# A change to a kernel

A Trainium2 kernel in raw Bass. Each change is traced through the code before it is run; then its result is given, and at the end why.

## The inputs

From the reference program:

~~~python
D_MODEL = 1024
BATCH = 1
SEQ = 512
DEPTH = 1
N_HEADS = 8
N_KV_HEADS = 2
HEAD_DIM = 64
GQA_GROUP = N_HEADS // N_KV_HEADS
ATTN_DIM = N_HEADS * HEAD_DIM
KV_DIM = N_KV_HEADS * HEAD_DIM
WINDOW = 128
ATTN_BLOCK = 128
ROT_DIM = HEAD_DIM // 4
ROPE_THETA = 500000.0
CONV_DIM = D_MODEL // 2
CONV_WIDTH = 3
SPLIT_SIZES = (ATTN_DIM, KV_DIM, KV_DIM, CONV_DIM, CONV_DIM, CONV_DIM, D_MODEL, D_MODEL)
PROJ_WIDTH = sum(SPLIT_SIZES)
SPLIT_POINTS = tuple(int(v) for v in np.cumsum(SPLIT_SIZES)[:-1])
N_GROUPS = 4
EXPERTS_PER_GROUP = 8
N_EXPERTS = N_GROUPS * EXPERTS_PER_GROUP
TOP_K = 2
D_FF_EXPERT = D_MODEL // 4
MOE_BLOCK = 128
NORM_EPS = 1e-6
MASK_VALUE = -1e30
DEPTH_2 = 2
ROPE_DIM = HEAD_DIM // 4
Q_BLOCK = 128
D_FF = 4 * D_MODEL
A_HEADS = 8
A_NOPE = HEAD_DIM - ROPE_DIM
A_KV_RANK = 256
IDX_HEADS = 8
IDX_DIM = 64
TOPK_MAX = 256
B_HEADS = 8
C_HEADS = 16
C_KV_GROUPS = 2
C_HPG = C_HEADS // C_KV_GROUPS
CMP_LEN = 32
CMP_STRIDE = 16
CMP_HIDDEN = 2 * HEAD_DIM
def setup_inputs(seed=0):
    out = dict(first_inputs(seed))
    for name, value in second_inputs(seed + 1).items():
        if name != "x":
            out[name + "_2"] = value
    return out
def setup_inputs(seed=0):
    import zlib
    import numpy as np
    out = dict(_drawn_inputs(seed))
    spreads = {}
    factors = {'q_norm_g': 6.533,
     'k_norm_g': 6.849,
     'attn_sink': 8.0,
     'b_router_group': 7.468,
     'b_router_expert': 4.617,
     'attn_norm_2': 3.842,
     'a_kv_norm_2': 8.0,
     'a_kidx_norm_2': 6.146,
     'c_b_gate_2': 18.426,
     'c_pe_k_2': 134.875,
     'c_pe_v_2': 188.552,
     'final_norm_2': 22.824,
     'mlp_norm_2': 4.717}
    for name, (base, spread) in spreads.items():
        noise = np.random.default_rng([zlib.crc32(name.encode()), seed]).standard_normal(out[name].shape)
        drawn = base * np.exp(spread * noise) if base else spread * noise
        out[name] = __import__('jax').numpy.asarray(drawn.astype(out[name].dtype))
    for name, factor in factors.items():
        out[name] = (out[name] * factor).astype(out[name].dtype)
    return out
~~~

## The kernel

This version passes the check below. Parts that the changes do not touch are left out, as marked.

~~~python
import concourse.bass as bass
from concourse import mybir
from concourse.alu_op_type import AluOpType as ALU
from contextlib import ExitStack
import numpy as np
F32 = mybir.dt.float32
F32R = mybir.dt.float32r
I32 = mybir.dt.int32
ACT = mybir.ActivationFunctionType
X = mybir.AxisListType.X
P = 128
T = 512
NT = T // P
D = 1024
KD = D // P
HD = 64
ROT = 8
EPS = 1e-6
NEG = -1e30
SCALE = HD ** -0.5
E = 32
G = 4
# ... lines 23 to 28 stand in the diff
F = 4096
NF = F // P
N_CMP = 31
CMP_LEN, CMP_STRIDE = 32, 16
CMP_TURN, CMP_FIRST, CMP_SECOND = 6, 16, 40
QUAD, WIDE = 4, 66
KEEP = 128
RING = 3
BIG = 18952
SLOT = 4096
# ... lines 39 to 84 left out
def mlp_steps():
    steps, job = [], 0
    order = [("up", 0)]
    for e in range(1, EIGHTHS):
        order += [("up", e), ("down", e - 1)]
    for kind, e in order + [("down", EIGHTHS - 1)]:
        steps.append((kind, e, job))
        job += UP_JOBS if kind == "up" else DOWN_JOBS
# ... lines 93 to 95 left out
JOBS, WIDTH = {}, {}
_at = 0
for _n, _w in (("vec", 1),
               ("norm0", KD), ("kv", NT), ("q", 2 * NT), ("cc", 4), ("cx", 4), ("cb", 4), ("ga", KD),
               ("gc0", 4), ("turn_q", 6), ("gc1", 4), ("turn_o0", 4), ("merge", 2 * KD), ("wo", 3 * NT), ("tail1", NT + KD),
               ("ranks", 1), ("table", 1), ("moe", 5 * PAIRS),
# ... lines 102 to 107 left out
    JOBS[_n], WIDTH[_n] = _at, _w
    _at += _w
TAIL = {"wo": 1, "ao": 3, "mlp0": 4, "no": 5}
SPLIT_NORMS = (3, 4, 5)
def job(stage, i):
    n = i - WIDTH[stage]
    return JOBS[stage] + i if n < 0 else JOBS[f"tail{TAIL[stage]}"] + (0, 1, 2, 5)[n]
# ... lines 115 to 120 left out
def split_pieces():
    pieces = []
    def stage(chunk, k, cuts, name, first, per):
        for n, (c0, c1) in enumerate(cuts):
            pieces.append((chunk, k, c0, c1, job(name, first + per * (n + 1) - 1), start))
# ... lines 126 to 132 left out
    for n in range(4):
        for c, chunk in enumerate(("cp", "ap")):
            pieces.append((chunk, 4, 2 * P * n, 2 * P * (n + 1), job("merge", 4 * n + 2 + c), start))
    start = len(pieces)
    for c in range(2):
        stage(f"wo{c}", KD, halves, "wo", 2 * NT * c, NT)
# ... lines 139 to 141 left out
    for l, name in enumerate(("ao", "no")):
# ... lines 143 to 145 left out
        for kind, e, first in MLP_STEPS:
            if kind == "up":
                stage(f"up{l}{e}", KD, halves, f"mlp{l}", first, 2)
            else:
                stage(f"down{l}{e}", UP_JOBS, ((0, 512), (512, 1024)), f"mlp{l}", first, NT)
# ... lines 151 to 176 left out
def moe_job(b, what):
    return MOE_JOBS[what, b]
def weight_plan(w):
# ... lines 180 to 184 left out
    def whole(name, src, last=None):
# ... lines 186 to 207 left out
    def mlp(l):
        down = kview(w["mlp_w2_2"][l])
# ... lines 210 to 225 left out
def build(nc, w, out):
    ctx = ExitStack()
    with ctx:
# ... lines 229 to 236 left out
        def sem(name):
            return ctx.enter_context(nc.semaphore(name))
# ... lines 239 to 241 left out
        hT = sb("hT", [P, KD, T])
        tok = sb("tok", [P, NT, D])
        ring = sb("ring", [P, RING, SLOT])
        big = sb("big", [P, BIG])
        scr = sb("scr", [P, 7, T])
# ... lines 247 to 254 left out
        psS = [ctx.enter_context(nc.psum_tensor(f"psS{i}", [P, 512], F32)) for i in range(2)]
# ... lines 256 to 264 left out
        earlier = cst("before")
# ... lines 266 to 285 left out
        merged_whole = tok.rearrange("p t d -> p (t d)").rearrange("p (m n) -> p m n", m=KD)
        moe_parts = (("logit", 144), ("w1", 512), ("w2", 512), ("w3", 512), ("oh1", 128), ("oh2", 128), ("asg", 128),
                    ("rank", 128), ("cnt", 32), ("spill", 32), ("incl", 32), ("obase", 32), ("s", 256), ("xg", 2048),
                    ("xT", 2048), ("sg", 512), ("hid", 512), ("hidT", 512), ("y", 2048), ("picked", NT * D), ("down", 4096))
        a2 = carve(moe_parts)
        a3_parts = (("bv", NT * 8 * WIDE), ("bqT", 2048), ("bkT", 2048), ("aqT", 2048), ("kiT", 512), ("krT", 512),
                    ("ckvT", 1024), ("wb", 64), ("sel", 1152), ("kh", 2048), ("vh", NT * 8 * WIDE),
                    ("ncum", 512), ("sp", 96))
        a3 = carve(a3_parts)
        a4 = carve((("keys", 4096), ("part", 1024), ("win", 3072), ("queries", 4096), ("kv", NT * 776), ("gate", 192),
                    ("kc", 64), ("vcBD", 256), ("hid", 512), ("cmpst", 64), ("cmpout", 512)))
        hT_hi = over("hT_hi", [P, KD, T], "hT", 0)
# ... lines 298 to 300 left out
        hid_hi = [over(f"hid_hi{i}", [P, UP_JOBS, T], *at) for i, at in enumerate((("tok", 0), ("big", 12288)))]
        hid_lo = [over(f"hid_lo{i}", [P, UP_JOBS, T], *at) for i, at in enumerate((("tok", 2048), ("big", 14336)))]
        a1_gc = sum(n for _, n in a1_parts[:-1])
        hT_hi_early = over("hT_hi_early", [P, KD, T], "big", a1_gc)
        hT_lo_early = over("hT_lo_early", [P, KD, T], "tok", 0)
        conv_hi, conv_lo = (over(name, [P, 4, T], "hT", at) for name, at in (("conv_hi", 0), ("conv_lo", 4 * T)))
        attn_hi = over("attn_hi", [P, 4, T], "big", 0)
        attn_lo = over("attn_lo", [P, 4, T], "scr", 0)
# ... lines 309 to 314 left out
        nsa_q = [over("nsa_q0", [P, 8, T], "hT", 0), over("nsa_q1", [P, 8, T], "big", 8192)]
# ... lines 316 to 321 left out
        ring_lo = [over(f"ring_lo{i}", [P, SLOT], "ring", SLOT * i) for i in range(RING)]
        q_w_hi = [over(f"q_w_hi{i}", [P, 2048], "big", a1_gc - 4096 + 2048 * i) for i in range(2)]
        early_hi = [over(f"early_hi{i}", [P, KD * P], *at) for i, at in enumerate((("scr", 5 * T), ("big", BIG - KD * P)))]
# ... lines 325 to 328 left out
        proj_ready = sem("proj_ready")
# ... lines 330 to 368 left out
        rows_stored = sem("rows_stored")
        gathered = [sem(f"gathered{i}") for i in range(2)]
        gu_ready = sem("gu_ready")
        gu_taken = sem("gu_taken")
# ... lines 373 to 375 left out
        spill_arrived = sem("spill_arrived")
# ... lines 377 to 381 left out
        spill_part = sem("spill_part")
        spill_hidden = sem("spill_hidden")
# ... lines 384 to 388 left out
        picked = [sem(f"picked{i}") for i in range(NT)]
# ... lines 390 to 398 left out
        stored = sem("stored")
        second_in_hi = sem("second_in_hi")
        second_in_lo = sem("second_in_lo")
        conv_in_hi = sem("conv_in_hi")
        conv_in_lo = sem("conv_in_lo")
        attn_in_hi = sem("attn_in_hi")
        attn_in_lo = sem("attn_in_lo")
# ... lines 406 to 413 stand in the diff
        cmp_zeroed = sem("cmp_zeroed")
        dve_chain = sem("dve_chain")
        act_chain = sem("act_chain")
        block = ctx.enter_context(nc.Block())
        items, groups, ending = [], [], {}
        def tok_part(t, h):
            return tok[:, t, h * HD:(h + QUAD) * HD].rearrange("p (j d) -> p j d", d=HD)
        def close_group(**what):
# ... lines 422 to 430 left out
            groups.append(dict(kind=kind, first=first, end=len(items), quad=quads + 1, part=parts + 1, add=adds + 1,
                               **what))
        band, causal = cst("band"), cst("causal")
        for g in range(2):
            for t in range(NT):
                lo, hi = max(0, t - 1), min(NT - 1, t + 1)
                n = (hi - lo + 1) * P
                for j in range(4):
                    items.append(dict(kind="band", head=4 * g + j, t=t, n=n, blocks=list(range(lo, hi + 1)),
                                      mask=band[:, (lo - t + 1) * P:(lo - t + 1) * P + n],
                                      scores=[(band_q[:, 4 * g + j, t * P:(t + 1) * P],
                                               band_k[:, g, part, lo * P:lo * P + n]) for part in range(2)],
# ... lines 443 to 460 left out
        for h in range(8):
# ... lines 462 to 468 left out
            close_group(to=tok[:, :, (8 + h) * HD:(9 + h) * HD], adds=False)
        for h in range(8):
# ... lines 471 to 477 left out
            close_group(to=tok[:, :, h * HD:(h + 1) * HD], adds=False)
# ... lines 479 to 485 left out
        part_out = a4["part"][:, 0:QUAD * HD].rearrange("p (j d) -> p j d", d=HD)
# ... lines 487 to 493 left out
        def pair_group(c, g, branch, t):
            n = (t + 1) * P
            for j in range(4 * c, 4 * c + 4):
                items.append(dict(kind="pair", head=8 * g + j, t=t, n=n, blocks=list(range(t + 1)), mask=cmask(t),
                                  scores=[(query(j, g)[:, t * P:(t + 1) * P], nsa_k[:, branch, g, part, 0:n])
                                          for part in range(2)],
# ... lines 500 to 505 left out
        def cmp_group(c, t):
# ... lines 507 to 509 left out
            heads = tok[:, t, :].rearrange("p (g j d) -> p g j d", g=2, d=HD)[:, :, 4 * c:4 * c + 4, :]
# ... lines 511 to 520 left out
        S, PR, PT = ([scr[:, i, :] for i in at] for at in ((0, 1), (2, 3, 4), (5, 6)))
# ... lines 522 to 531 left out
        xg = a2["xg"].rearrange("p (b n) -> p b n", b=2)
        xT = a2["xT"].rearrange("p (b k n) -> p b k n", b=2, k=KD)
        hot_row = a2["xg"][:, 0:2 * NT * P].rearrange("p (c n) -> p c n", c=2 * NT)
        hot_block = a2["xT"][:, 0:2 * NT * NB].rearrange("p (c n) -> p c n", c=2 * NT)
        sg = a2["sg"].rearrange("p (b n) -> p b n", b=2)
        ehid = a2["hid"].rearrange("p (b n) -> p b n", b=2)
        ehidT = a2["hidT"].rearrange("p (b n) -> p b n", b=2)
        ey = a2["y"].rearrange("p (b n) -> p b n", b=2)
        at_oh = sum(n for _, n in moe_parts[:[k for k, _ in moe_parts].index("oh1")])
        at = sum(n for _, n in moe_parts[:[k for k, _ in moe_parts].index("xg")])
        rows_of = [a2["picked"].rearrange("p (t n) -> p t n", t=NT),
                   big[:, at:at + NT * D].rearrange("p (t n) -> p t n", t=NT)]
        krd = scr[:, 2, :].rearrange("p (t n) -> p t n", t=NT)
        kid = scr[:, 3, :].rearrange("p (t n) -> p t n", t=NT)
        wuk = a3["aqT"][:, 0:1024].rearrange("p (m h d) -> p m h d", m=2, h=8)
        asg = a2["asg"].rearrange("p (t n) -> p t n", t=NT)
        gexp, pexp = a2["w1"][:, 32:48], a2["s"][:, 24:28]
        sp_terms = a3["sp"][:, 64:96].rearrange("p (t n) -> p t n", t=NT)
        def sp_part(k):
            return a3["sp"][:, 32 * k:32 * k + 32]
# ... lines 552 to 586 left out
        in_ring = [n for n in names if n != "experts"]
        slot_of = {n: i % RING for i, n in enumerate(in_ring)}
        gu_slot = [experts_at % RING, (experts_at + 1) % RING]
        dn_slot = (experts_at + 2) % RING
        arrived_at, total = {}, [0] * RING
        for name, pieces, _ in plan:
            if name != "experts":
                total[slot_of[name]] += 16 * len(pieces)
# ... lines 595 to 604 stand in the diff
                return proj_ready, JOBS[name] + int(n) + 1
            if last:
                return proj_ready, job(*last) + 1
            return weight_lo, max(n for n, piece in enumerate(SPLIT) if piece[0] == name) + 1
        def product(eng, n, i=0):
            eng.wait_ge(proj_ready, i * 10 + (n + 1))
        def copied(eng, n, i=0):
            eng.wait_ge(proj_evacuated[n % 2], i * 5 + (n // 2 + 1))
# ... lines 613 to 617 left out
        def raw_piece(c):
            name, k, c0, c1, _, _ = SPLIT[c]
            words = [pieces[0][1] for n, pieces, _ in plan if n == name][0]
            return slot(name)[:, 0:words].rearrange("p (k n) -> p k n", k=k)[:, :, c0:c1]
        def part(parts, c):
# ... lines 623 to 636 left out
        def piece_used(eng, c):
            if c >= SPLIT[c][5] + 2:
                product(eng, SPLIT[c - 2][4])
        def turned_whole(t, half):
            return scr[:, (2 * t + half) % 6, :].rearrange("p (k n) -> p k n", k=4)
        def shifted(n, dst, copy, eng):
            product(eng, n)
            copy(dst[0:HD, :], bank(n)[0:HD, :])
            copy(dst[HD:P, 0:T - 1], bank(n)[HD:P, 1:T]).then_inc(proj_evacuated[n % 2], 1)
        def spilled(eng):
            eng.wait_ge(slots_ready, 2)
            return eng.value_load(spill_expert[0:1, 0:1], min_val=0, max_val=SPILL)
        @block.sync
        def _(sp):
# ... lines 651 to 695 stand in the diff
                    experts()
                    sp.wait_ge(picked[NT - 1], 32)
                    continue
                s = slot_of[name]
                if s in held:
                    sp.wait_ge(*held[s])
                for piece in pieces:
                    first, words, width, c0, c1, src = piece
                    dst = ring[:, s, first:first + words].rearrange("p (k n) -> p k n", n=width)[:, :, c0:c1]
                    sp.dma_start(dst, src).then_inc(w_arrived[s], 16)
                held[s] = last_use(name, last)
            for t in range(NT):
                sp.wait_ge(final_ready, t + 1)
                sp.dma_start(out[0][t * P:(t + 1) * P, :], tok[:, t, :]).then_inc(stored, 16)
            sp.wait_ge(stored, NT * 16)
        @block.gpsimd
        def _(pool):
            def split_weight(c):
                piece_used(pool, c)
                pool.wait_ge(weight_hi, c + 1)
                nc.gpsimd.tensor_tensor(part(w_lo, c), raw_piece(c), part(w_hi, c).bitcast(F32), ALU.subtract)\
# ... lines 717 to 722 left out
            product(pool, JOBS["gc1"] + 3)
# ... lines 724 to 733 left out
            pool.wait_ge(rows_stored, 16)
            for b in range(PAIRS):
                if b >= 2:
                    product(pool, moe_job(b - 2, "turn") + 1)
                pool.indirect_dma_start(xg[:, b % 2, :], None, rows_dram[:, :],
                                        bass.IndirectOffsetOnAxis(ap=slot_token[:, b:b + 1], axis=0))\
                    .then_inc(gathered[b % 2], 16)
            def fetch(outputs):
                for p in range(2):
                    pool.wait_ge(y_written[p], 16 * (PAIRS // 2))
                for t in range(NT):
                    for k in range(2):
                        c = k * NT + t
                        pool.indirect_dma_start(rows_of[k][:, t, :], None, outputs,
                                                bass.IndirectOffsetOnAxis(ap=yrow[:, c:c + 1], axis=0))\
                            .then_inc(picked[t], 16)
            with pool.If(spilled(pool) > 0):
                for j in range(SPILL):
                    pool.wait_ge(spill_free, j + 1)
                    pool.indirect_dma_start(xg[:, 0, :], None, rows_dram[:, :],
                                            bass.IndirectOffsetOnAxis(ap=slot_token[:, PAIRS + j:PAIRS + j + 1], axis=0))\
# ... lines 755 to 757 left out
            with pool.Else():
                fetch(y_dram[0:PAIRS * P, :])
            pool.wait_ge(combined, NT)
            nc.gpsimd.memset(wuk.rearrange("p m h d -> p (m h d)"), 0.0).then_inc(latent_zeroed, 1)
            nc.gpsimd.memset(scr[:, 2, :], 0.0).then_inc(latent_zeroed, 1)
# ... lines 763 to 772 left out
            product(pool, JOBS["bv"] + 2 * NT - 1)
# ... lines 774 to 787 left out
            product(pool, job("nq", WIDTH["nq"] - 1))
# ... lines 789 to 794 left out
        def _(pe):
# ... lines 796 to 802 left out
            def turn(n, sources, i=0):
# ... lines 804 to 807 left out
                ins.then_inc(proj_ready, 1)
            def token_major(stage, name, width, first=0, before_norm=None):
                need(name)
                s = slot(name)
                for t in range(NT):
                    o = begin(job(stage, first + t))
                    for k in range(KD):
                        ins = pe.matmul(o[:, 0:width], hT[:, k, t * P:(t + 1) * P], s[:, k * width:(k + 1) * width],
                                        start=(k == 0), stop=(k == KD - 1))
                    ins.then_inc(proj_ready, 1)
                    if before_norm:
                        tail(before_norm, t)
            def feature_major(first, name, some=range(4)):
                need(name)
                s = slot(name)
                for m in some:
# ... lines 824 to 827 left out
                    ins.then_inc(proj_ready, 1)
# ... lines 829 to 905 left out
            def turn_twice(n, sources):
# ... lines 907 to 912 left out
                ins.then_inc(proj_ready, 1)
            def split_product(n, width, terms):
# ... lines 915 to 920 left out
                ins.then_inc(proj_ready, 1)
            def piece(c):
                pe.wait_ge(weight_lo, c + 1)
                pe.wait_ge(weight_hi, c + 1)
                return part(w_hi, c), part(w_lo, c)
            def split_token_major(stage, chunk, first, low, before_norm=None, high=hT_hi):
                for half in range(2):
                    c = SPLIT_AT[chunk] + half
                    wh, wl = piece(c)
                    for t in range(NT):
                        split_product(job(stage, first + NT * half + t), wh.shape[2],
# ... lines 932 to 940 left out
            def out_projection(n, name):
                for k in range(KD):
                    turn(JOBS[f"turn_o{n}"] + k, [tok[:, t, k * P:(k + 1) * P] for t in range(NT)])
# ... lines 944 to 948 left out
            def mlp(l):
                stage = f"mlp{l}"
                for kind, e, first in MLP_STEPS:
                    for half in range(2):
                        wh, wl = piece(SPLIT_AT[f"{kind}{l}{e}"] + half)
                        if kind == "up":
                            for f in range(2):
                                split_product(job(stage, first + 2 * half + f), T,
                                              [(wh[:, k, f * P:(f + 1) * P], wl[:, k, f * P:(f + 1) * P],
                                                hT_hi[:, k, :], hT_lo[:, k, :]) for k in range(KD)])
                        else:
                            pe.wait_ge(hidden_lo, l * NF + (e + 1) * UP_JOBS)
                            pe.wait_ge(hidden_hi, l * NF + (e + 1) * UP_JOBS)
                            for t in range(NT):
                                split_product(job(stage, first + NT * half + t), 512,
# ... lines 964 to 993 left out
            for c in range(4):
                turn(JOBS["turn_o0"] + c, [tok[:, t, c * P:(c + 1) * P] for t in range(NT)])
# ... lines 996 to 1001 left out
            for m in range(KD):
                for c, (high, low) in enumerate(((conv_hi, conv_lo), (attn_hi, attn_lo))):
                    wh, wl = piece(SPLIT_AT["cp"] + 2 * (m // 2) + c)
                    cols = slice(m % 2 * P, (m % 2 + 1) * P)
                    split_product(JOBS["merge"] + 2 * m + c, T, [(wh[:, k, cols], wl[:, k, cols], high[:, k, :], low[:, k, :])
# ... lines 1007 to 1009 left out
            split_token_major("wo", "wo0", 0, merged_lo, high=merged_hi)
            split_token_major("wo", "wo1", 2 * NT, merged_lo, TAIL["wo"], merged_hi)
# ... lines 1012 to 1022 left out
            ins.then_inc(proj_ready, 1)
# ... lines 1024 to 1028 left out
            ins.then_inc(proj_ready, 1)
            def turn_rows(b):
                p = b % 2
                pe.wait_ge(gathered[p], (b // 2 + 1) * 16)
                for c in range(2):
                    turn(moe_job(b, "turn") + c, [xg[:, p, (4 * c + k) * P:(4 * c + k + 1) * P] for k in range(4)])
            def hidden(b):
                pe.wait_ge(gu_taken, b + 1)
                turn(moe_job(b, "hidden"), [ehid[:, b % 2, k * P:(k + 1) * P] for k in range(2)])
# ... lines 1038 to 1057 stand in the diff
                    pe.wait_ge(gu_taken, b - 1)
                for k in range(KD):
                    if k == KD // 2 and b + 1 < PAIRS:
                        turn_rows(b + 1)
# ... lines 1062 to 1068 stand in the diff
            turn_rows(0)
            for b in range(PAIRS):
                expert_pair(b)
            hidden(PAIRS - 1)
            down(PAIRS - 1)
            def spill_block(j):
                pe.wait_ge(spill_gathered, j * 16)
                for c in range(2):
                    for k in range(4):
                        ins = pe.transpose(psT[c][:, k * P:(k + 1) * P], xg[:, 0, (4 * c + k) * P:(4 * c + k + 1) * P], ident)
                ins.then_inc(spill_turned, 1)
# ... lines 1080 to 1086 stand in the diff
                for k in range(2):
                    ins = pe.transpose(psS[1][:, k * P:(k + 1) * P], ehid[:, 0, k * P:(k + 1) * P], ident)
                ins.then_inc(spill_hidden_turned, 1)
                pe.wait_ge(spill_hidden_copied, j)
# ... lines 1091 to 1097 stand in the diff
            with pe.If(spilled(pe) > 0):
                product(pe, moe_job(PAIRS - 1, "down") + 1)
                pe.nop().then_inc(spill_free, 1)
                with pe.Fori(1, SPILL + 1) as j:
                    spill_block(j)
            norm(2)
            normed_in(2)
            token_major("ax", "ax", 352)
# ... lines 1106 to 1116 left out
            for j in range(4):
# ... lines 1118 to 1121 left out
                ins.then_inc(proj_ready, 1)
            for t in range(NT):
# ... lines 1124 to 1126 left out
                ins.then_inc(proj_ready, 1)
            for j in range(4):
                turn(JOBS["turn_qi"] + j, [tok[:, t, 512 + j * P:512 + (j + 1) * P] for t in range(NT)])
# ... lines 1130 to 1133 left out
            ins.then_inc(proj_ready, 1)
            copied_all(pe, "turn_qi", 4)
            for t in range(1, NT):
                for h in range(8):
                    n, r = JOBS["index"] + 8 * (t - 1) + h, 64 * (h % 2)
                    pe.matmul(begin(n)[:, 0:(t + 1) * P], qiT[r:r + 64, h // 2, t * P:(t + 1) * P],
                              kiT[r:r + 64, 0:(t + 1) * P], start=True, stop=True).then_inc(proj_ready, 1)
            feature_major(JOBS["bq"], "bq")
            for j in range(4):
                turn(JOBS["turn_aq"] + j, [tok[:, t, j * P:(j + 1) * P] for t in range(NT)])
# ... lines 1144 to 1162 left out
            def queries(j):
                turn(JOBS["turn_nq"] + j, [tok[:, t, j * P:(j + 1) * P] for t in range(NT)])
# ... lines 1165 to 1169 left out
            def compress(step):
# ... lines 1171 to 1178 left out
                elif step == CMP_FIRST:
                    copied_all(pe, "cmp", 5)
                    for s, kind in enumerate("kv"):
# ... lines 1182 to 1188 left out
                        ins.then_inc(proj_ready, 1)
                elif step == CMP_SECOND:
# ... lines 1191 to 1197 left out
                    ins.then_inc(proj_ready, 1)
# ... lines 1199 to 1203 left out
                    ins.then_inc(proj_ready, 1)
# ... lines 1205 to 1213 left out
        def _(act):
# ... lines 1215 to 1224 left out
            def norm_tile(n, t):
# ... lines 1226 to 1234 left out
                A(tok[:, t, :], x[:, t, :], ACT.Square, accum_out=ss[:, c]).then_inc(sumsq_ready, 1)
# ... lines 1236 to 1249 left out
            def norm(n):
# ... lines 1251 to 1257 left out
                if n == 1:
                    act.wait_ge(normed, NT * 2)
                    act.dma_start(rows_dram.rearrange("(t p) d -> p t d", p=P), tok[:, :, :]).then_inc(rows_stored, 16)
# ... lines 1261 to 1286 left out
            def split_weight(c):
# ... lines 1288 to 1290 left out
                A(part(w_hi, c), raw_piece(c), ACT.Copy).then_inc(weight_hi, 1)
# ... lines 1292 to 1323 left out
            for dst, src in loads:
                act.dma_start(dst, src).then_inc(const_loaded, 16)
# ... lines 1326 to 1329 left out
            for dst, src in later_loads:
                act.dma_start(dst, src).then_inc(params_loaded, 16)
# ... lines 1332 to 1335 left out
            for k in range(KD):
                A(hT_hi_early[:, k, :], hT[:, k, :], ACT.Copy).then_inc(early_in_hi, 1)
# ... lines 1338 to 1405 left out
            def hidden_out(b):
# ... lines 1407 to 1410 left out
                A(ehidT[:, b % 2, :], bank(n)[:, 0:F_E], ACT.Copy).then_inc(proj_evacuated[n % 2], 1)
# ... lines 1412 to 1424 left out
            def expert_pair(b):
# ... lines 1426 to 1430 left out
                act.wait_ge(gu_ready, b + 1)
                if b >= 2:
                    act.wait_ge(gu_taken, b - 1)
                A(sg[:, p, :], psS[p][:, 0:F_E], ACT.Sigmoid).then_inc(silu_ready, 1)
                if b:
                    outputs(b - 1)
            def spill_block(j):
                act.wait_ge(spill_gu, j)
                A(sg[:, 0, :], psS[0][:, 0:F_E], ACT.Sigmoid).then_inc(spill_silu, 1)
                act.wait_ge(spill_hidden_turned, j)
                A(ehidT[:, 0, :], psS[1][:, 0:F_E], ACT.Copy).then_inc(spill_hidden_copied, 1)
# ... lines 1442 to 1445 left out
                act.dma_start(y_dram[bass.ds(j * P + (PAIRS - 1) * P, P), :], ey[:, 0, :]).then_inc(spill_written, 16)
# ... lines 1447 to 1453 left out
            with act.If(spilled(act) > 0):
                act.wait_ge(y_written[0], 16 * (PAIRS // 2))
# ... lines 1456 to 1460 left out
            for k in range(KD):
                A(second_hi[:, k, :], hT[:, k, :], ACT.Copy).then_inc(second_in_hi, 1)
# ... lines 1463 to 1588 left out
        def _(dve):
# ... lines 1590 to 1594 left out
            def tt(o, a, b, op):
                return nc.vector.tensor_tensor(o, a, b, op)
# ... lines 1597 to 1647 left out
            def rope(view, heads, temps, signal=None):
# ... lines 1649 to 1661 left out
                else:
                    tt(x2, t3, t4, ALU.add).then_inc(signal, 1)
# ... lines 1664 to 1719 left out
            def weigh(g):
                group, f = groups[g], quad_factor(g)
                if group["kind"] in ("band", "pair"):
                    dve.wait_ge(factor_part, group["part"])
# ... lines 1724 to 1797 left out
            for k in range(KD):
                dve.wait_ge(early_in_hi, k + 1)
                tt(hT_lo_early[:, k, :], hT[:, k, :], hT_hi_early[:, k, :].bitcast(F32), ALU.subtract).then_inc(early_in_lo, 1)
# ... lines 1801 to 1863 left out
            for m in range(KD):
# ... lines 1865 to 1868 left out
                for c in range(2):
                    copied(dve, JOBS["merge"] + 2 * m + c)
# ... lines 1871 to 1874 left out
            for c in range(3):
                for t in range(NT):
                    add_to_x("wo", NT * c + t, t, 256 * c, 256 * (c + 1))
            norm(1, lambda t: add_to_x("wo", 3 * NT + t, t, 768, 1024))
            logit = a2["logit"].rearrange("p (t n) -> p t n", t=NT)
            dve.wait_ge(logits_ready, NT)
            link(tt(logit, psS[0][:, 0:NT * 36].rearrange("p (t n) -> p t n", t=NT),
# ... lines 1882 to 1892 left out
            def s4(k):
                return a2["s"][:, 4 * k:4 * k + 4]
            where, gbest, best1, best2, den, pick = (s4(k) for k in range(6))
            g16 = a2["w1"][:, 0:16].rearrange("p (t n) -> p t n", t=NT)
            hot_g = a2["w1"][:, 16:32].rearrange("p (t n) -> p t n", t=NT)
            work = a2["w2"][:, 0:128].rearrange("p (t n) -> p t n", t=NT)
            inside = a2["w3"][:, 0:128].rearrange("p (t n) -> p t n", t=NT)
            oh = [a2[k].rearrange("p (t n) -> p t n", t=NT) for k in ("oh1", "oh2")]
# ... lines 1901 to 1917 left out
            steps = a2["s"][:, 160:160 + KD - 1]
            link(ts(steps, iota[:, 0:KD - 1], 65.0, float(ROWS), ALU.add, ALU.mult))
            link(nc.vector.memset(a2["w2"][:, 160:192], 1.0))
            n = JOBS["ranks"]
            o = evac_to(n)
            rank = a2["rank"].rearrange("p (t n) -> p t n", t=NT)
            cnt, spill, incl, obase = a2["cnt"], a2["spill"], a2["incl"], a2["obase"]
            nc.vector.tensor_copy(a2["rank"], o[:, 0:P])
            nc.vector.tensor_copy(cnt, o[:, P:P + E]).then_inc(proj_evacuated[n % 2], 1)
            copied(dve, n)
            def over(dst, src, count, op):
                each_step = a2["w3"][:, 256:256 + count * (KD - 1)].rearrange("p (c n) -> p c n", c=count)
                link(tt(each_step, src.unsqueeze(2).broadcast_to([P, count, KD - 1]),
# ... lines 1931 to 1933 left out
            link(nc.vector.tensor_tensor_scan(incl, a2["w2"][:, 160:192], spill, 0.0, ALU.mult, ALU.add))
            link(tt(obase, incl, spill, ALU.subtract))
            link(ts(obase, obase, float(PAIRS - 1), None, ALU.add))
            rk, ek, ob, q, tmp, blk, row, upper = (a2["s"][:, 32 + 8 * j:40 + 8 * j] for j in range(8))
            shape = [P, 2, NT, E]
            both = big[:, at_oh:at_oh + 2 * NT * E].rearrange("p (k t n) -> p k t n", k=2, t=NT)
            work4 = a2["w3"][:, 0:256].rearrange("p (k t n) -> p k t n", k=2, t=NT)
            work8 = a2["w3"][:, 0:256].rearrange("p (c n) -> p c n", n=E)
# ... lines 1942 to 1950 left out
            link(ts(upper, ek, float(PAIRS), None, ALU.is_ge))
            link(nc.vector.scalar_tensor_tensor(out=ek, in0=upper, scalar=-float(PAIRS), in1=ek, op0=ALU.mult, op1=ALU.add))
# ... lines 1953 to 1973 left out
            which, number = a2["s"][:, 176:176 + SPILL], a2["s"][:, 192:192 + SPILL]
            reach = a2["w3"][:, 0:SPILL * E].rearrange("p (j n) -> p j n", j=SPILL)
# ... lines 1976 to 1982 left out
            gain2 = row_gain
            def turned_rows(b):
                n = moe_job(b, "turn")
                if b >= 2:
                    dve.wait_ge(gu_ready, b - 1)
                for half in range(2):
                    product(dve, n + half)
# ... lines 1990 to 2004 stand in the diff
            def spill_block(j):
                dve.wait_ge(spill_turned, j)
                for half in range(2):
                    ins = tt(xT[:, 0, 4 * half:4 * half + 4, :], psT[half][:, :].rearrange("p (k n) -> p k n", k=4),
# ... lines 2009 to 2017 stand in the diff
            def combine(t):
                dve.wait_ge(picked[t], 32)
                for k in range(2):
                    ins = nc.vector.scalar_tensor_tensor(out=x[:, t, :], in0=rows_of[k][:, t, :], scalar=g12[:, k, t:t + 1],
                                                         in1=x[:, t, :], op0=ALU.mult, op1=ALU.add)
                    if k == 0:
                        link(ins)
                ins.then_inc(combined, 1)
            norm(2, combine)
            for k in range(KD):
                dve.wait_ge(second_in_hi, k + 1)
                tt(second_lo[:, k, :], hT[:, k, :], second_hi[:, k, :].bitcast(F32), ALU.subtract).then_inc(second_in_lo, 1)
            copied_all(dve, "ax", NT)
            sq = scr[:, 4:6, :].rearrange("p a n -> p (a n)")
            temps = scr.rearrange("p a n -> p (a n)")[:, 0:1024]
# ... lines 2033 to 2053 left out
            for half in range(2):
                for t in range(NT):
                    n = JOBS["aq"] + NT * half + t
                    ts(tok[:, t, 256 * half:256 * (half + 1)], evac_to(n)[:, 0:256], SCALE).then_inc(proj_evacuated[n % 2], 1)
            copied_all(dve, "ai", 2 * NT)
            rope(tok[:, :, 512:1024].rearrange("p t (h d) -> p t h d", d=HD), 8, temps)
            copied_all(dve, "aq", 2 * NT)
            rope(tok[:, :, 0:512].rearrange("p t (h d) -> p t h d", d=HD), 8, temps)
# ... lines 2062 to 2093 left out
            temps = scr.rearrange("p a n -> p (a n)")
# ... lines 2095 to 2098 left out
            for c in range(4):
                for t in range(NT):
                    n = JOBS["nq"] + NT * c + t
                    ts(tok[:, t, :].rearrange("p (j g d) -> p j g d", g=2, d=HD)[:, 4 * (c % 2):4 * (c % 2) + 4, c // 2, :],
                       evac_to(n)[:, 0:256].rearrange("p (j d) -> p j d", d=HD), SCALE).then_inc(proj_evacuated[n % 2], 1)
                if c % 2 == 1:
                    copied_all(dve, "nq", NT * (c + 1))
                    dve.wait_ge(heads_ready, 3 + c // 2)
                    rope(tok.rearrange("p t (j g d) -> p t j g d", g=2, d=HD)[:, :, :, c // 2, :], 8, temps, heads_ready)
# ... lines 2108 to 2183 left out
~~~

## The check

Each version is built for the chip and then run in the instruction-level simulator with its race detector on. The run must end, and the outputs must be finite and agree with the reference within bounds. A version can fail by a data race, a semaphore race, a deadlock, NaN or inf, wrong values, a read of memory that it has not written, or a refusal by the build. The simulator fills memory that was never written with NaN and refuses most reads of bytes that still belong to an earlier tile.

## Change 1, to the kernel above

~~~diff
--- before.py
+++ after.py
@@ -23,6 +23,7 @@
 EG = E // G
 F_E = 256
 PAIRS = E // 2
+UNITS = 5
 ROWS = P // 2
 SPILL = 15
 NB = PAIRS + SPILL
@@ -406,8 +407,8 @@
         merged = sem("merged")
         merged_in_hi = sem("merged_in_hi")
         merged_in_lo = sem("merged_in_lo")
-        gu_arrived = [sem(f"gu_arrived{i}") for i in range(2)]
-        dn_arrived = [sem(f"dn_arrived{i}") for i in range(2)]
+        gu_arrived = [sem(f"gu_arrived{i}") for i in range(UNITS)]
+        dn_arrived = [sem(f"dn_arrived{i}") for i in range(UNITS)]
         hidden_part = sem("hidden_part")
         latent_zeroed = sem("latent_zeroed")
         latent_weights = sem("latent_weights")
@@ -595,10 +596,12 @@
                 arrived_at[name] = total[slot_of[name]]
         def slot(name):
             return ring[:, slot_of[name], :]
-        gu_words = [[ring[:, i, :] for i in gu_slot], [hT.rearrange("p k n -> p (k n)"), a2["picked"]]]
-        dn_words = [[words[:, p * 2048:(p + 1) * 2048] for p in range(2)] for words in (ring[:, dn_slot, :], a2["down"])]
-        gu = [[words.rearrange("p (h k n) -> p k h n", h=2, k=KD) for words in half] for half in gu_words]
-        dn = [[words.rearrange("p (k n) -> p k n", k=2) for words in half] for half in dn_words]
+        gu_words = [ring[:, gu_slot[0], :], ring[:, gu_slot[1], :], a2["picked"], hT.rearrange("p k n -> p (k n)"),
+                    tok.rearrange("p t d -> p (t d)")]
+        dn_words = [scr[:, 0:4, :].rearrange("p a n -> p (a n)"), ring[:, dn_slot, 0:2048], ring[:, dn_slot, 2048:4096],
+                    a2["down"][:, 0:2048], a2["down"][:, 2048:4096]]
+        gu = [words.rearrange("p (h k n) -> p k h n", h=2, k=KD) for words in gu_words]
+        dn = [words.rearrange("p (k n) -> p k n", k=2) for words in dn_words]
         def last_use(name, last):
             if isinstance(last, str):
                 name, n = last.split("+")
@@ -651,45 +654,58 @@
             for t in range(NT):
                 sp.dma_start(x[:, t, :], w["x"][0][t * P:(t + 1) * P, :]).then_inc(x_loaded[t], 16)
             held = {}
-            def load_gate_up(buffer, e, signal):
+            def load_gate_up(unit, e, signal):
                 for o, a in ((0, w["w_gate_e"]), (KD * F_E, w["w_up_e"])):
                     src = a[0][e].rearrange("e (p k) n -> p (e k n)", k=KD)
-                    sp.dma_start(buffer[:, o:o + KD * F_E], src).then_inc(signal, 16)
-            def load_down(buffer, e, signal):
-                src = w["w_down_e"][0][e].rearrange("e (k p) n -> p (e k) n", p=P)
-                sp.dma_start(buffer, src).then_inc(signal, 16)
-            def one(e):
-                return slice(e, e + 1)
+                    sp.dma_start(gu_words[unit][:, o:o + KD * F_E], src).then_inc(signal, 16)
+            def load_down(unit, e, signal):
+                src = w["w_down_e"][0][e].rearrange("e (p k) n -> p (e k n)", k=2)
+                sp.dma_start(dn_words[unit], src).then_inc(signal, 16)
             def experts():
-                for half in range(2):
-                    sp.wait_ge(*held[gu_slot[half]])
-                    load_gate_up(gu_words[0][half], one(PAIRS * half), gu_arrived[0])
+                def gate_up(n):
+                    if n >= UNITS:
+                        sp.wait_ge(gu_ready, (n - UNITS) // 2 + 1)
+                    e = PAIRS * (n % 2) + n // 2
+                    load_gate_up(n % UNITS, slice(e, e + 1), gu_arrived[n % UNITS])
+                def down(n):
+                    if n >= UNITS:
+                        product(sp, moe_job((n - UNITS) // 2, "down") + 1)
+                    e = PAIRS * (n % 2) + n // 2
+                    load_down(n % UNITS, slice(e, e + 1), dn_arrived[n % UNITS])
+                sp.wait_ge(*held[gu_slot[0]])
+                gate_up(0)
+                product(sp, JOBS["merge"] + 2 * KD - 1)
+                down(0)
+                sp.wait_ge(*held[gu_slot[1]])
+                gate_up(1)
+                product(sp, job("wo", WIDTH["wo"] - 1))
                 sp.wait_ge(*held[dn_slot])
-                for half in range(2):
-                    load_down(dn[0][half], one(PAIRS * half), dn_arrived[0])
-                product(sp, job("wo", WIDTH["wo"] - 1))
-                load_gate_up(gu_words[1][1], one(PAIRS + 1), gu_arrived[1])
-                for half in range(2):
-                    load_down(dn[1][half], one(PAIRS * half + 1), dn_arrived[1])
+                down(1)
+                gate_up(2)
+                down(2)
+                down(3)
                 sp.wait_ge(logits_ready, NT)
-                load_gate_up(gu_words[1][0], one(1), gu_arrived[1])
-                for b in range(2, PAIRS):
-                    sp.wait_ge(gu_ready, b - 1)
-                    for half in range(2):
-                        load_gate_up(gu_words[b % 2][half], one(PAIRS * half + b), gu_arrived[b % 2])
-                    product(sp, moe_job(b - 2, "down") + 1)
-                    for half in range(2):
-                        load_down(dn[b % 2][half], one(PAIRS * half + b), dn_arrived[b % 2])
+                gate_up(3)
+                down(4)
+                sp.wait_ge(rows_stored, 16)
+                gate_up(4)
+                gate_up(5)
+                down(5)
+                for b in range(3, PAIRS):
+                    gate_up(2 * b)
+                    gate_up(2 * b + 1)
+                    down(2 * b)
+                    down(2 * b + 1)
                 with sp.If(spilled(sp) > 0):
                     for j in range(SPILL):
                         sp.wait_ge(spill_free, j + 1)
                         e = sp.value_load(spill_expert[0:1, j + 1:j + 2], min_val=0, max_val=E - 1)
-                        load_gate_up(gu_words[0][0], bass.ds(e, 1), spill_arrived)
-                        load_down(dn[0][0], bass.ds(e, 1), spill_arrived)
+                        load_gate_up(0, bass.ds(e, 1), spill_arrived)
+                        load_down(0, bass.ds(e, 1), spill_arrived)
                     sp.wait_ge(spill_free, SPILL + 1)
                 for half in range(2):
-                    held[gu_slot[half]] = (gu_ready, PAIRS - 1)
-                held[dn_slot] = (proj_ready, moe_job(PAIRS - 2, "down") + 2)
+                    held[gu_slot[half]] = (gu_ready, PAIRS)
+                held[dn_slot] = (proj_ready, moe_job(PAIRS - 1, "down") + 2)
             sp.wait_ge(const_loaded, CONST_LOADS * 16)
             for name, pieces, last in plan:
                 if name == "experts":
@@ -1038,20 +1054,22 @@
             def down(b):
                 p, n = b % 2, moe_job(b, "down")
                 copied(pe, moe_job(b, "hidden"))
-                pe.wait_ge(dn_arrived[p], 32 * (b // 2 + 1))
+                for e in (2 * b, 2 * b + 1):
+                    pe.wait_ge(dn_arrived[e % UNITS], 16 * (e // UNITS + 1))
                 for part in range(2):
                     o = begin(n + part)
                     for k in range(2):
                         for half in range(2):
                             at = ROWS * half
                             ins = pe.matmul(o[at:at + ROWS, :], ehidT[:, p, k * P + at:k * P + at + ROWS],
-                                            dn[p][half][:, k, part * 512:(part + 1) * 512], start=(k == 0), stop=(k == 1))
+                                            dn[(2 * b + half) % UNITS][:, k, part * 512:(part + 1) * 512], start=(k == 0), stop=(k == 1))
                     ins.then_inc(proj_ready, 1)
             def expert_pair(b):
                 p = b % 2
                 if b:
                     hidden(b - 1)
-                pe.wait_ge(gu_arrived[p], 64 * (b // 2 + 1))
+                for e in (2 * b, 2 * b + 1):
+                    pe.wait_ge(gu_arrived[e % UNITS], 32 * (e // UNITS + 1))
                 for m in range(2):
                     copied(pe, moe_job(b, "turn") + m)
                 if b >= 2:
@@ -1062,7 +1080,7 @@
                     for half in range(2):
                         at = ROWS * half
                         ins = pe.matmul(psS[p][at:at + ROWS, :].rearrange("p (h n) -> p h n", h=2), xT[:, p, k, at:at + ROWS],
-                                        gu[p][half][:, k], start=(k == 0), stop=(k == KD - 1))
+                                        gu[(2 * b + half) % UNITS][:, k], start=(k == 0), stop=(k == KD - 1))
                 ins.then_inc(gu_ready, 1)
                 if b:
                     down(b - 1)
@@ -1080,7 +1098,7 @@
                 pe.wait_ge(spill_arrived, j * 48)
                 pe.wait_ge(spill_scaled, j)
                 for k in range(KD):
-                    ins = pe.matmul(psS[0][:, :].rearrange("p (h n) -> p h n", h=2), xT[:, 0, k, :], gu[0][0][:, k],
+                    ins = pe.matmul(psS[0][:, :].rearrange("p (h n) -> p h n", h=2), xT[:, 0, k, :], gu[0][:, k],
                                     start=(k == 0), stop=(k == KD - 1))
                 ins.then_inc(spill_gu, 1)
                 pe.wait_ge(spill_hidden, j)
@@ -1091,7 +1109,7 @@
                 for half in range(2):
                     for k in range(2):
                         ins = pe.matmul(psO[half][:, :], ehidT[:, 0, k * P:(k + 1) * P],
-                                        dn[0][0][:, k, half * 512:(half + 1) * 512], start=(k == 0), stop=(k == 1))
+                                        dn[0][:, k, half * 512:(half + 1) * 512], start=(k == 0), stop=(k == 1))
                 ins.then_inc(spill_down, 1)
                 pe.wait_ge(spill_copied, j)
                 pe.nop().then_inc(spill_free, 1)
@@ -1990,15 +2008,17 @@
                     tt(xT[:, b % 2, 4 * half:4 * half + 4, :], bank(n + half)[:, :].rearrange("p (k n) -> p k n", k=4),
                        gain2[:, 4 * half:4 * half + 4].unsqueeze(2).broadcast_to([P, 4, P]), ALU.mult)\
                         .then_inc(proj_evacuated[(n + half) % 2], 1)
+            def by_row(a, split=False):
+                return a.rearrange("p (k m) -> p k m", k=2) if split else a.rearrange("p (m k) -> p k m", k=2)
             def expert_pair(b):
                 p = b % 2
                 if b + 1 < PAIRS:
                     turned_rows(b + 1)
                 o = psS[p]
                 dve.wait_ge(silu_ready, b + 1)
-                tt(ehid[:, p, :], o[:, 0:F_E], sg[:, p, :], ALU.mult).then_inc(hidden_part, 1)
+                tt(sg[:, p, :], o[:, 0:F_E], sg[:, p, :], ALU.mult).then_inc(hidden_part, 1)
                 dve.wait_ge(hidden_part, b + 1)
-                tt(ehid[:, p, :], o[:, F_E:2 * F_E], ehid[:, p, :], ALU.mult).then_inc(gu_taken, 1)
+                tt(by_row(ehid[:, p, :], True), by_row(o[:, F_E:2 * F_E]), by_row(sg[:, p, :]), ALU.mult).then_inc(gu_taken, 1)
             turned_rows(0)
             for b in range(PAIRS):
                 expert_pair(b)
@@ -2009,9 +2029,10 @@
                              gain2[:, 4 * half:4 * half + 4].unsqueeze(2).broadcast_to([P, 4, P]), ALU.mult)
                 ins.then_inc(spill_scaled, 1)
                 dve.wait_ge(spill_silu, j)
-                tt(ehid[:, 0, :], psS[0][:, 0:F_E], sg[:, 0, :], ALU.mult).then_inc(spill_part, 1)
+                tt(sg[:, 0, :], psS[0][:, 0:F_E], sg[:, 0, :], ALU.mult).then_inc(spill_part, 1)
                 dve.wait_ge(spill_part, j)
-                tt(ehid[:, 0, :], psS[0][:, F_E:2 * F_E], ehid[:, 0, :], ALU.mult).then_inc(spill_hidden, 1)
+                tt(by_row(ehid[:, 0, :], True), by_row(psS[0][:, F_E:2 * F_E]), by_row(sg[:, 0, :]), ALU.mult)\
+                    .then_inc(spill_hidden, 1)
             with dve.If(spilled(dve) > 0):
                 with dve.Fori(1, SPILL + 1) as j:
                     spill_block(j)
~~~

### Trace

1. Hunks in order.
- `UNITS = 5`.
- `gu_arrived` and `dn_arrived` grow from two semaphores each to five each.
- `gu_words`, `dn_words`, `gu`, `dn` become flat lists of five. Gate/up units lie in ring `gu_slot[0]`, ring `gu_slot[1]`, `a2["picked"]`, `hT`, `tok`. Down units lie in `scr[:, 0:4]`, two halves of ring `dn_slot`, two halves of `a2["down"]`.
- Sync: loaders take a unit index, the down rows become `(p k)`, the load order is new, and `held` is raised.
- PE: arrival waits per expert, operands indexed by `(2 * b + half) % UNITS`; the spill block uses `gu[0]`, `dn[0]`.
- DVE: the partial product goes to `sg`, and the second product is written permuted into `ehid`, in the pair and spill paths.

2. Sizes. A gate/up unit needs 2·KD·F_E = 4096 words. A ring slot has 4096, `picked` NT·D = 4096, `hT` 8·512 = 4096, `tok` 4·1024 = 4096. A down unit needs 2·1024 = 2048 words: `scr[:, 0:4]` is 4·512, and each half slot or half of `down` is 2048. No storage is added. Ten arrival semaphores replace four; no sum over all semaphores can be formed, and the growth is six.

3. Expert mapping. `e = PAIRS * (n % 2) + n // 2` gives n=0 expert 0, n=1 expert 16, n=7 expert 19, n=31 expert 31. PE for pair b, half h reads unit `(2b+h) % 5`, hence n=2b+h and expert 16h+b. The old loads were `one(PAIRS * half + b)`, so the mapping agrees.

4. Arrival counts. Each `load_gate_up` issues two DMAs of 16, and PE waits `32 * (e // UNITS + 1)`. For n=31, unit 1 has had n=1,6,11,16,21,26,31, seven loads, 224; the wait is 32·7 = 224. The down wait is 16·7 = 112 from seven single DMAs. Could a later load fill an earlier count? The next load into a unit waits for `gu_ready` or for the down product, both signalled by PE matmuls after PE passed the arrival wait. Only one use per unit is outstanding, as the Trainium skill's DMA page asks (one semaphore per in-flight slot). Closed.

5. Reuse in the steady state. `gate_up(5)` waits `gu_ready >= 1`: unit 0's n=0 belongs to pair 0. `gate_up(9)` waits 4//2+1 = 3: n=4 belongs to pair 2. `gate_up(31)` waits 26//2+1 = 14: n=26 is pair 13. `down(5)` waits for pair 0's second down job, `down(9)` for pair 2's, `down(31)` for pair 13's. In each case the wait covers the exact previous reader.

6. Does the sync queue deadlock? `down(5)` needs PE's `down(0)`, issued in `expert_pair(1)` after its gate/up matmuls on n=2,3; those loads and dn 0,1 precede it. `down(7)` needs `down(1)` in `expert_pair(2)`, which needs n=4,5, both already issued. `down(9)` needs `down(2)` in `expert_pair(3)`, which needs n=6,7, issued at b=3. In general `down(2b+1)` needs pair b-2, run inside `expert_pair(b-1)`, whose gate/up weights were loaded one trip earlier. For b=15 this is `down(13)` inside `expert_pair(14)`, needing n=28,29 from trip 14. The cycle does not exist.

7. Early waits. `held[gu_slot[0]]`, the last merge product, `held[gu_slot[1]]`, the last `wo` product, `held[dn_slot]`, `logits_ready`, `rows_stored` all come from work that needs no weight from `experts` on in the plan. `rows_stored` comes from ACT after `act.wait_ge(normed, NT * 2)`, which needs no expert weight. Nothing waits on a later sync instruction.

8. `scr[:, 0:4]` as down unit 0: is it still in use when `down(0)` is issued? `attn_lo = over("attn_lo", [P, 4, T], "scr", 0)` occupies exactly these 2048 words and is read as the low part in the merge products, c=1. The wait `product(sp, JOBS["merge"] + 2 * KD - 1)` is the last of those products, m=7, c=1, and PE matmuls complete in order. Could DVE's merge evacuation use the same words as a temporary? Lines 1865-1868 and 1871-1874 are left out; a temporary there inside the m loop would destroy `attn_lo` while PE still needs it, unless only the last trip used it. `early_hi[0]` starts at 5T, outside. `S`, `PR`, `PT` feed the attention output that precedes `attn_lo`.

9. The same words until the end of the experts. The printed `norm` writes its square into `tok`; the routing views printed are all in `a2`. `turned_whole` also names `scr`, with its callers left out; `SPLIT_NORMS = (3, 4, 5)` does not include norm 1, though that constant's connection to it is not printed. The printed later writers, `memset(scr[:, 2, :])` and the rope `temps`, follow `combined`, which follows the gathers and all down products. No conflict is printed; some exposure stays in left-out lines.

10. `tok` as gate/up unit 4. Its bytes are read by the `rows_dram` store and by the PE transposes that make the normed `hT`. `sp.wait_ge(logits_ready, NT)` precedes, and logits are computed after those turns; `sp.wait_ge(rows_stored, 16)` covers the DMA's read. The last use is n=29, pair 14. Norm 2's write into `tok` comes after `combine`, which waits `picked`, which follows `y_written` for all pairs. Closed.

11. `hT` is loaded after `logits_ready`, and `a2["picked"]` and `a2["down"]` after the last `wo` product, the points where the same memory was released before. `picked` is a weight unit up to n=27, pair 13; `fetch` overwrites it only after both `y_written` totals. `rows_of[1]` covers xg and xT, 2048+2048 words, not `down`.

12. Release of ring slots. Units 0 and 1 last serve n=30 and 31, so `(gu_ready, PAIRS)` = 16 is right. `dn_slot` holds units 1 and 2, the last being n=31, pair 15; `moe_job(PAIRS - 1, "down") + 2` is its second part's count. If there is spill, `spill_free >= SPILL + 1` guards unit 0 as well.

13. Down layout. The source row is `(p k)` with k=2, so partition m, block k holds row 2m+k. `by_row(a)` reads `(m k)` as [k, m], hidden index 2m+k; `by_row(..., True)` writes it at k·128+m. PE transposes 128-column blocks, giving partition m, block k = hidden 2m+k. The sums match. The spill path uses the same permutation and the same loader, three DMAs, 48, against `j * 48`.

14. DVE operands. Each product has one PSUM input and one SBUF input, within the PSUM page's limit of one; outputs are fp32 SBUF. The step-2 views are [P, 2, 128] on both inputs and the output. The read of `sg` after its write is covered by `hidden_part` or `spill_part`. Now in place on `sg`: ACT rewrites `sg[:, p]` only after `gu_taken >= b-1`, signalled by the DVE op that last reads it. For spill j=1 ACT follows `spill_gu`, after PE's `hidden(15)` waited `gu_taken >= 16`; later j chain through `spill_hidden` and PE.

15. `ehid[:, p]` at pair b is rewritten after `silu_ready >= b+1`, hence after `gu_ready >= b+1`, hence after PE's `hidden(b-2)` transposes. Dropping the first write to `ehid` removes a write and no needed wait.

16. Weighing. Counts, reuse, order and permutation all close. The riskiest new access is the load into `scr[:, 0:4]`, closed on the printed lines by `product(sp, JOBS["merge"] + 2 * KD - 1)`; a left-out user of `scr` would show as a data race. The forecast is a pass.

Verdict before the run: it passes the check (chance of passing: 82 in 100).

### Result

The version passed the check. It also gave the right result on a Trainium2 chip.

## Why change 1 passed

A near version failed with a data race:

~~~text
PsumBankConflict: PSUM bank conflict (core 0): DVE READ(psA1) and the earlier PE WRITE(psA1) both use PSUM bank 1, partitions 0-31, and nothing orders them: the earlier instruction is PE instruction #1916 and engine DVE is only synchronized with PE instructions through #1907.
Prior Instruction I-3568 :  PE Matmult wait:S[dn_arrived1]>=16 out=[dt.float32@psA1_set:[[512, 64], [1, 512]]] in=[dt.float32@scr_54_set:[[3584, 128], [1, 512]], dt.float32@big_53_set+7696:[[18952, 128], [1, 64]]] start_tensor_calc=True stop_tensor_calc=False tile_size=(128, 64) tile_position=(0, 0) 
[cut]
~~~

From that version to this one:

~~~diff
--- before.py
+++ after.py
@@ -1055,6 +1055,6 @@
                 p, n = b % 2, moe_job(b, "down")
                 copied(pe, moe_job(b, "hidden"))
-                for n in (2 * b, 2 * b + 1):
-                    pe.wait_ge(dn_arrived[n % UNITS], 16 * (n // UNITS + 1))
+                for e in (2 * b, 2 * b + 1):
+                    pe.wait_ge(dn_arrived[e % UNITS], 16 * (e // UNITS + 1))
                 for part in range(2):
                     o = begin(n + part)
@@ -1069,6 +1069,6 @@
                 if b:
                     hidden(b - 1)
-                for n in (2 * b, 2 * b + 1):
-                    pe.wait_ge(gu_arrived[n % UNITS], 32 * (n // UNITS + 1))
+                for e in (2 * b, 2 * b + 1):
+                    pe.wait_ge(gu_arrived[e % UNITS], 32 * (e // UNITS + 1))
                 for m in range(2):
                     copied(pe, moe_job(b, "turn") + m)
~~~

The place that could most easily break is the job number in PE's `down(b)`. It is set by `p, n = b % 2, moe_job(b, "down")` and used after the new waits in `o = begin(n + part)`. The passing loop is `for e in (2 * b, 2 * b + 1)`, so `n` still holds the down job when the output bank is claimed.

The near version loops with `n` itself. Python keeps the last value, so at b=0 `n` leaves the loop as 1, and the two parts call `begin(1)` and `begin(2)`. The message fits: the PE write waits on `dn_arrived1` >= 16, reads `scr` (down unit 0), and goes to 64 partitions of `psA1`, of which the message names 0-31 for the conflict. That is the first down matmul of pair 0.

The body of `begin` is left out. Judging by `copied`, with so low a job number it likely does not wait for the latest evacuation of that bank, so PE writes a bank that DVE has still to read. The DVE instruction is not named; a read of `turned_rows` is likely.

The deciding rule comes from the message and from the Trainium skill's PSUM page: two engines may not touch one bank and quadrant unordered. In `expert_pair` the same rename changes no printed use.

The trace in hindsight. The forecast was right. One detail of step 14 is false: it counts the output among the step-2 views, but `by_row(..., True)` has unit step, and only the two inputs step by 2. The shape [P, 2, 128] is right for all three, and nothing in the forecast rests on the slip. The counts in steps 4 to 6 recompute: seven loads for unit 1, so 224 and 112, and waits of 3 and 14. Steps 13 to 15 hold for the permutation, `sg` and `ehid`.

The omission is the loop name: no step checks that `n` from `moe_job(b, "down")` survives the new loop in `down`, which is the near version's fault.

Steps 7 to 10 rest partly on left-out lines: the plan order, the merge temporaries in `scr`, other `scr` users, and the turns before the logits. The simulator pass shows no conflict there on this input, and the chip run gave the right result. The `scr` doubt, ranked riskiest, was not where the near version broke.

To carry over. When a change adds a loop inside a kernel-building Python function, check that its loop variable does not rebind a name, such as a job or bank number, that later lines of that function still use.
